# A change to a kernel

A Trainium2 kernel in Tile. Each change is traced through the code before it is run; then its result is given, and at the end why.

## The inputs

From the reference program:

~~~python
D_MODEL = 1024
BATCH = 1
SEQ = 512
DEPTH = 2
POOL_WIDTH = D_MODEL // 4
FOURIER_WIDTH = D_MODEL // 4
ATTN_WIDTH = D_MODEL // 2
POOL_WINDOWS = (2, 4, 8, 16)
N_POOL_GROUPS = len(POOL_WINDOWS)
POOL_GROUP_DIM = POOL_WIDTH // N_POOL_GROUPS
N_FOURIER_GROUPS = 4
FOURIER_GROUP_DIM = FOURIER_WIDTH // N_FOURIER_GROUPS
ATTN_HEADS = 4
ATTN_HEAD_DIM = ATTN_WIDTH // (2 * ATTN_HEADS)
ATTN_V_DIM = 2 * ATTN_HEAD_DIM
Q_BLOCK = 128
D_FF = 2816
IN_COLS = POOL_WIDTH + FOURIER_WIDTH + 3 * ATTN_WIDTH
NORM_EPS = 1e-6
N_MIXERS = 2
N_NSA_LAYERS = (DEPTH + 1) // 2
N_HGRN_LAYERS = DEPTH // 2
NSA_HEADS = 16
NSA_KV_GROUPS = 4
NSA_GROUP_SIZE = NSA_HEADS // NSA_KV_GROUPS
NSA_HEAD_DIM = D_MODEL // NSA_HEADS
NSA_Q_DIM = NSA_HEADS * NSA_HEAD_DIM
NSA_KV_DIM = NSA_KV_GROUPS * NSA_HEAD_DIM
NSA_IN_DIM = NSA_Q_DIM + 6 * NSA_KV_DIM + 3 * NSA_HEADS
CMP_BLOCK = 32
CMP_STRIDE = 16
SEL_BLOCK = 64
N_SELECT = 8
WINDOW = 512
Q_BLOCK_2 = 32
FORCED_SCORE = 1.0e4
def setup_inputs(seed=0):
    out = dict(first_inputs(seed))
    for name, value in second_inputs(seed + 1).items():
        if name != "x":
            out[name + "_2"] = value
    return out
def setup_inputs(seed=0):
    import zlib
    import numpy as np
    out = dict(_drawn_inputs(seed))
    spreads = {}
    factors = {'ada_b_2': 3.345,
     'norm_g_2': 4.691,
     'nsa_q_gain_2': 8.0,
     'nsa_k_gain_2': 8.0,
     'nsa_cmp_pe_2': 8.0,
     'hgrn_lower_bounds_2': 8.0,
     'hgrn_out_gain_2': 8.0}
    for name, (base, spread) in spreads.items():
        noise = np.random.default_rng([zlib.crc32(name.encode()), seed]).standard_normal(out[name].shape)
        drawn = base * np.exp(spread * noise) if base else spread * noise
        out[name] = jnp.asarray(drawn.astype(out[name].dtype))
    for name, factor in factors.items():
        out[name] = (out[name] * factor).astype(out[name].dtype)
    return out
~~~

## The kernel

This version passes the check below. Parts that the changes do not touch are left out, as marked.

~~~python
import math
from contextlib import ExitStack
import numpy as np
import concourse.bass as bass
import concourse.tile as tile
from concourse import mybir
from concourse.masks import make_identity
F32 = mybir.dt.float32
F32R = mybir.dt.float32r
I32 = mybir.dt.int32
AF = mybir.ActivationFunctionType
OP = mybir.AluOpType
AX = mybir.AxisListType
PSUM = bass.MemoryType.PSUM
P = 128
T = 512
D = 1024
KD = D // P
FF = 2816
EPS = 1e-6
DEPTH = 2
NB2 = 24
MRAW = 7
def constants():
# ... lines 25 to 30 left out
    for g in range(2):
        s = slice(64 * g, 64 * g + 64)
        ccs[0, s, s] = np.cos(ang64) * norm
        ccs[1, s, s] = -np.sin(ang64) * norm
    inv = np.zeros((2, P, T))
    for g, w in enumerate((2, 4, 8, 16)):
        left = w // 2
        right = w - 1 - left
        cnt = np.minimum(n + right + 1, T) - np.maximum(n - left, 0)
        inv[g // 2, 64 * (g % 2):64 * (g % 2) + 64] = (1.0 / cnt)[None]
    y = np.arange(7 * P)
    dist = -np.abs(np.arange(P)[:, None] - (y[None, :] - 3 * P))
    z = np.arange(5 * P)
    d = z - (P - 1)
# ... lines 45 to 59 left out
    out = {
        "k_tri": t[:, None] < t[None],
        "k_e128": np.tile(P * np.arange(32), (P, 1)),
        "k_tok": np.concatenate([tok, tok + T], 1) - 2047,
        "k_iota": np.tile(n, (P, 1)),
        "k_lvl": np.tile(np.stack(sm, 1), (4, 1, 1)),
# ... lines 66 to 68 left out
        "k_dft64": ccs,
        "k_inv": inv,
        "k_dist": dist,
    }
    return {k: np.ascontiguousarray(v, dtype=np.float32) for k, v in out.items()}
class Net:
    def __init__(self, tc, ctx, a):
        self.tc, self.nc, self.a = tc, tc.nc, a
        self.ctx = ctx
        self.sb = ctx.enter_context(tc.tile_pool(name="sb", bufs=1))
        self.ps = ctx.enter_context(tc.tile_pool(name="ps", bufs=1, space=PSUM))
        self.dram = ctx.enter_context(tc.tile_pool(name="dram", bufs=1, space=bass.MemoryType.DRAM))
        self.n = 0
        self.raw = {}
        self.routers, self.mods, self.yd, self.ahead = {}, {}, [], False
    def t(self, tag, shape=(P, T), dt=F32, bufs=1, pool=None):
        self.n += 1
        return (pool or self.sb).tile(list(shape), dt, tag=tag, name=f"{tag}_{self.n}", bufs=bufs)
    def p(self, tag, shape=(P, T)):
        self.n += 1
        bufs = {"mm": 3, "at": 3, "tr": 1, "ms": 1}[tag]
        return self.ps.tile(list(shape), F32, tag=tag, name=f"{tag}_{self.n}", bufs=bufs)
    def setup(self):
# ... lines 92 to 111 left out
        for l in range(DEPTH):
            for name in ("ffn1_norm", "mix_norm", "ffn2_norm"):
                put((name, l), a[name][l])
            put(("pool_scale", l), a["pool_scale"][l])
            put(("attn_head_norm", l), a["attn_head_norm"][l])
        put("final_norm", a["final_norm"])
# ... lines 118 to 135 left out
        t, at, _ = self.stacks[-1]
# ... lines 137 to 145 left out
    def flush(self):
        nc = self.nc
        t = self.stacks[-1][0]
        pt = self.p("ms")
        nc.tensor.transpose(pt[:, :P], t, self.ident)
        c = self.t(f"cols{len(self.stacks)}", (P, P))
        nc.vector.tensor_copy(c, pt[:, :P])
        self.stacks[-1][2] = c
    def col(self, name, k=0, n=1):
        i, at = self.col_at[name]
        return self.stacks[i][2][:, at + k:at + k + n]
    def rawtile(self, key, ap, kt, cols):
        if key not in self.raw:
            t = self.t("raw", (P, 2048), bufs=3)
            v = t[:, :kt * cols].rearrange("p (k n) -> p k n", k=kt)
            self.nc.sync.dma_start(v, ap.rearrange("(k p) n -> p k n", p=P))
            self.raw[key] = v
        return self.raw[key]
    def split(self, src, kt, cols):
        nc = self.nc
        hi = self.t("hi", (P, 1024), F32R, bufs=3)[:, :kt * cols].rearrange("p (k n) -> p k n", k=kt)
        lo = self.t("lo", (P, 1024), F32R, bufs=3)[:, :kt * cols].rearrange("p (k n) -> p k n", k=kt)
        nc.scalar.activation(hi, src, AF.Copy)
        nc.vector.tensor_tensor(lo, src, hi, op=OP.subtract)
        return hi, lo
    def wcols(self, name, w, c0, k0=0, kt=KD):
        u = c0 // 256 * 256
        n = min(256, w.shape[1] - u)
        r = self.rawtile((name, u, k0), w[k0 * P:(k0 + kt) * P, u:u + n], kt, n)
        m = min(P, w.shape[1] - c0)
        return self.split(r[:, :, c0 - u:c0 - u + m], kt, m)
    def mm3(self, out, lhs, rhs, first=True, last=True):
        nc = self.nc
        n = len(lhs)
        for k in range(n):
            (lh, ll), (rh, rl) = lhs[k], rhs[k]
            nc.tensor.matmul(out, lh, rh, start=first and k == 0, stop=False)
            nc.tensor.matmul(out, lh, rl, start=False, stop=False)
            nc.tensor.matmul(out, ll, rh, start=False, stop=last and k == n - 1)
    def lin_t(self, out, w, xs, first=True, last=True):
        hi, lo = w
        n = hi.shape[1]
        self.mm3(out, [(hi[:, k, :], lo[:, k, :]) for k in range(n)], xs, first, last)
    def stack(self, f, tag, bufs, pool, scale=None):
        nc = self.nc
        d = self.t("dup", (P, 544), bufs=2)[:, :T]
        for j in range(2):
            nc.sync.dma_start(d[64 * j:64 * j + 64, :], f)
        q = self.t(tag, dt=F32R, bufs=bufs, pool=pool)
        nc.scalar.activation(q, d, AF.Copy)
        nc.gpsimd.tensor_tensor(q[64:, :], d[64:, :], q[64:, :], op=OP.subtract)
        return q
# ... lines 198 to 201 left out
        at = 0
# ... lines 203 to 212 left out
    def score(self, out, q, ks, c, last=True):
        for x in range(2):
            self.nc.tensor.matmul(out, q, ks[x][:, c], start=x == 0, stop=last and x == 1)
    def rsqrt(self, out, src, tag, shape):
        nc = self.nc
        v = self.t(tag + "v", shape, bufs=2)
        h = self.t(tag + "h", shape, bufs=2)
        nc.vector.tensor_scalar(v, src, EPS, None, op0=OP.add)
        nc.vector.tensor_scalar(h.bitcast(I32), v.bitcast(I32), 1, None, op0=OP.arith_shift_right)
        nc.vector.tensor_scalar(out.bitcast(I32), h.bitcast(I32), -1, 0x5F3759DF, op0=OP.mult, op1=OP.add)
        for _ in range(3):
            nc.vector.tensor_tensor(h, out, out, op=OP.mult)
            nc.vector.scalar_tensor_tensor(h, h, -0.5, v, op0=OP.mult, op1=OP.mult)
            nc.vector.scalar_tensor_tensor(out, h, 1.5, out, op0=OP.add, op1=OP.mult)
    def rms_col(self, acc, weight):
        nc = self.nc
        pv = self.p("ms")
        for i in range(4):
            nc.tensor.matmul(pv[:, i:i + 1], acc[:, i * P:i * P + P], weight, start=True, stop=True)
        y = self.t("rcol", (P, 4), bufs=3)
        self.rsqrt(y, pv[:, :4], "rs", (P, 4))
        return y
    def rms_row(self, y, copy=True):
        nc = self.nc
        dg = self.t("tmp", bufs=6)
        for i in range(4):
            nc.vector.tensor_scalar(dg[:, i * P:i * P + P], self.ident, y[:, i:i + 1], None, op0=OP.mult)
        pb = self.p("ms")
        nc.tensor.matmul(pb, self.ones, dg, start=True, stop=True)
        if not copy:
            return pb
        rb = self.t("rb", bufs=2)
        nc.vector.tensor_copy(rb, pb)
        return rb
    def rms(self, acc, weight):
        y = self.rms_col(acc, weight)
        return self.rms_row(y), y
    def parts(self, src, scale, tag, bufs):
        nc = self.nc
        hi = self.t(tag + "h", src.shape, F32R, bufs=bufs)
        lo = self.t(tag + "l", src.shape, F32R, bufs=bufs)
        if scale is None:
            nc.scalar.activation(hi, src, AF.Copy)
            nc.vector.tensor_tensor(lo, src, hi, op=OP.subtract)
        else:
            nc.scalar.activation(hi, src, AF.Copy, scale=scale)
            nc.vector.scalar_tensor_tensor(lo, src, scale, hi, op0=OP.mult, op1=OP.subtract)
        return hi, lo
    def sumsq(self):
        return self.sumsqs((None,))[0]
    def sumsqs(self, gains):
        nc = self.nc
        accs = [None] * len(gains)
        for k in range(KD):
            for j, gain in enumerate(gains):
                s = self.t("tmp", bufs=6)
                nc.scalar.activation(s, self.xT[:, k, :], AF.Square, scale=1.0 if gain is None else self.col(gain, k))
                if accs[j] is None:
                    accs[j] = s
                else:
                    m = self.t("tmp", bufs=6)
                    nc.vector.tensor_tensor(m, accs[j], s, op=OP.add)
                    accs[j] = m
        return accs
    def enter(self, gain):
        xs = [self.parts(self.xT[:, k, :], self.col(gain, k), "x", 8) for k in range(KD)]
        rb, rc = self.rms(self.sumsq(), self.omean)
        return xs, rb, rc
    def load_x(self, x):
        nc = self.nc
        self.xT = self.t("xT", (P, KD, T))
        for i in range(4):
            r = self.t("raw", (P, 2048), bufs=3)[:, :D]
            nc.sync.dma_start(r, x[i * P:i * P + P, :])
            for h in range(2):
                pt = self.p("mm")
                for k in range(4):
                    c = (4 * h + k) * P
                    nc.tensor.transpose(pt[:, k * P:k * P + P], r[:, c:c + P], self.ident)
                nc.vector.tensor_copy(self.xT[:, 4 * h:4 * h + 4, i * P:i * P + P],
                                      pt.rearrange("p (k t) -> p k t", k=4))
    def store_x(self, out):
        nc = self.nc
        for i in range(4):
            r = self.t("raw", (P, 2048), bufs=3)[:, :D]
            for h in range(2):
                pt = self.p("mm")
                for k in range(4):
                    nc.tensor.transpose(pt[:, k * P:k * P + P], self.xT[:, 4 * h + k, i * P:i * P + P], self.ident)
                nc.vector.tensor_copy(r[:, h * T:h * T + T], pt)
            nc.sync.dma_start(out[i * P:i * P + P, :], r)
    def ffn(self, l, name, mod=None):
        nc, a = self.nc, self.a
        wg, wu, wd = (a[f"{name}_w_{s}"][l] for s in ("gate", "up", "down"))
        with self.tc.tile_pool(name=f"{name}{l}", bufs=1) as pool:
            bg = iter(())
            if mod is not None:
                bg = self.modulation(*mod, pool)
            xs, rb, _ = self.enter((f"{name}_norm", l))
            for c0, c1 in ((0, 6), (6, 12), (12, 18), (18, 22)):
                acts = []
                for f in range(c0, c1):
                    pg = self.p("mm")
                    self.lin_t(pg, self.wcols((name, l, "g"), wg, f * P), xs)
                    pu = self.p("mm")
                    self.lin_t(pu, self.wcols((name, l, "u"), wu, f * P), xs)
                    g = self.t("g", bufs=2, pool=pool)
                    nc.vector.tensor_tensor(g, pg, rb, op=OP.mult)
                    s = self.t("s", bufs=2, pool=pool)
                    nc.scalar.activation(s, g, AF.Silu)
                    u = self.t("u", bufs=2, pool=pool)
                    nc.vector.tensor_tensor(u, pu, rb, op=OP.mult)
                    nc.vector.tensor_tensor(u, s, u, op=OP.mult)
                    hi = self.t("ah", dt=F32R, bufs=8, pool=pool)
                    lo = self.t("al", dt=F32R, bufs=8, pool=pool)
                    nc.scalar.activation(hi, u, AF.Copy)
                    nc.vector.tensor_tensor(lo, u, hi, op=OP.subtract)
                    acts.append((hi, lo))
                    next(bg, None)
                for d in range(KD):
                    next(bg, None)
                    pd = self.p("mm")
                    self.lin_t(pd, self.wcols((name, l, "d"), wd, d * P, c0, c1 - c0), acts)
                    nc.vector.scalar_tensor_tensor(self.xT[:, d, :], pd, 0.5, self.xT[:, d, :],
                                                   op0=OP.mult, op1=OP.add)
            for _ in bg:
                pass
    def lam(self, l, lam_init):
        nc, a = self.nc, self.a
        v = self.t("tmp", bufs=6)[:, :256].rearrange("p (i d) -> p i d", i=4)
        for i, s in enumerate(("lam_q1", "lam_k1", "lam_q2", "lam_k2")):
            src = a[s][l]
            nc.sync.dma_start(v[:, i, :], bass.AP(src.tensor, src.offset, [[0, P], [1, 64]]))
        e = self.t("lame", (P, 2), bufs=1)
        j = self.t("tmp", bufs=6)[:, :64]
        for i in range(2):
            nc.vector.tensor_tensor_reduce(j, v[:, 2 * i, :], v[:, 2 * i + 1, :], 1.0, 0.0, OP.mult, OP.add,
                                           accum_out=e[:, i:i + 1])
        nc.scalar.activation(e, e, AF.Exp)
        n = self.t("lam", (P, 1), bufs=2)
        nc.vector.tensor_tensor(n, e[:, 1:2], e[:, 0:1], op=OP.subtract)
        nc.vector.tensor_scalar(n, n, -lam_init, None, op0=OP.add)
        return n
    def mixer(self, l):
        nc, a = self.nc, self.a
        w = a["w_in"][l]
        lam_init = 0.8 - 0.6 * math.exp(-0.3 * l)
        with self.tc.tile_pool(name=f"mix{l}", bufs=1) as pool:
            xs, rb, rc = self.enter(("mix_norm", l))
            nlam = self.lam(l, lam_init)
            dist = self.t("dist", (P, 7 * P), dt=F32R, pool=pool)
            dr = self.t("raw", (P, 2048), bufs=3)[:, :7 * P]
            nc.sync.dma_start(dr, a["k_dist"])
            nc.scalar.activation(dist, dr, AF.Copy)
            ys = [None] * 8
            v = self.t("v", (P, 4, T), pool=pool)
            heads = []
            for h in range(4):
                qk = []
                for s, c0, sc in (("q", 512, 0.125), ("k", 1024, 1.0)):
                    pt = self.p("mm")
                    self.lin_t(pt, self.wcols(("w_in", l), w, c0 + h * P), xs)
                    f = self.t("tmp", bufs=6)
                    nc.vector.scalar_tensor_tensor(f, pt, sc, rb, op0=OP.mult, op1=OP.mult)
                    for j in range(2):
                        r = slice(64 * j, 64 * j + 64)
                        if s == "q":
                            qk.append(self.stack(f[r], "qs", 4, pool))
                        else:
                            qk.append(self.double([f[r]], "kd", 4, pool))
                heads.append(qk)
                if h == 1:
                    for c in range(2):
                        self.mix_tok(("v", l, c), w, 1536 + 256 * c, xs, rc, v[:, :, 256 * c:256 * c + 256])
                if h >= 1:
                    self.diff_head(l, h - 1, heads[h - 1], dist, nlam, pool, v, ys, lam_init)
            self.diff_head(l, 3, heads[3], dist, nlam, pool, v, ys, lam_init)
            f = self.t("f", (P, 4, 256), pool=pool)
            self.mix_tok(("f", l), w, 256, xs, rc, f)
            self.fourier(l, f, pool, ys)
            self.pool_mix(l, w, xs, rb, pool, ys)
            wo = a["w_out"][l]
            for d in range(KD):
                pd = self.p("mm")
                self.lin_t(pd, self.wcols(("w_out", l), wo, d * P), ys)
                nc.vector.tensor_tensor(self.xT[:, d, :], pd, self.xT[:, d, :], op=OP.add)
    def mix_tok(self, key, w, c0, xs, rc, out, scale=1.0):
        nc = self.nc
        n = 256
        r = self.rawtile(key, w[:, c0:c0 + n], KD, n)
        wp = []
        for k in range(0, KD, 4):
            hi, lo = self.split(r[:, k:k + 4, :], 4, n)
            wp += [(hi[:, j, :], lo[:, j, :]) for j in range(4)]
        for i in range(4):
            pt = self.p("mm")
            lhs = [(h[:, i * P:i * P + P], o[:, i * P:i * P + P]) for h, o in xs]
            self.mm3(pt[:, :n], lhs, wp)
            nc.scalar.activation(out[:, i, :], pt[:, :n], AF.Copy, scale=scale if rc is None else rc[:, i:i + 1])
    def diff_head(self, l, h, qk, dist, nlam, pool, v, ys, lam_init):
        nc = self.nc
        slope = 2.0 ** (-8.0 * (h + 1) / 4)
        sid = self.t("sid", (P, P), dt=F32R, bufs=2, pool=pool)
        nc.scalar.activation(sid, self.ident, AF.Copy, scale=slope)
        at = self.t("attnT", (P, 4, T), bufs=1, pool=pool)
        for i in range(4):
            qs = slice(i * P, i * P + P)
            st = self.t("st", (P, 6), bufs=3, pool=pool)
            pr = []
            for j in range(2):
                s = self.p("at")
                self.score(s, qk[j][:, qs], qk[2 + j], slice(0, T), False)
                nc.tensor.matmul(s, sid, dist[:, (3 - i) * P:(3 - i) * P + T], start=False, stop=True)
                nc.vector.tensor_reduce(st[:, j:j + 1], s, axis=AX.X, op=OP.max, negate=True)
                e = self.t("e", bufs=4, pool=pool)
                nc.scalar.activation(e, s, AF.Exp, bias=st[:, j:j + 1], accum_out=st[:, 2 + j:3 + j])
                pr.append(e)
            nc.vector.reciprocal(st[:, 4:6], st[:, 2:4])
            nc.vector.tensor_tensor(st[:, 5:6], st[:, 5:6], nlam, op=OP.mult)
            nc.vector.tensor_scalar(pr[1], pr[1], st[:, 5:6], None, op0=OP.mult)
            nc.vector.scalar_tensor_tensor(pr[0], pr[0], st[:, 4:5], pr[1], op0=OP.mult, op1=OP.add)
            pt = self.p("tr")
            for k in range(4):
                nc.tensor.transpose(pt[:, k * P:k * P + P], pr[0][:, k * P:k * P + P], self.ident)
            nc.scalar.activation(at[:, :, qs], pt.rearrange("p (k t) -> p k t", k=4), AF.Copy)
        po = self.p("ms")
        for k in range(4):
            nc.tensor.matmul(po, v[:, k, h * P:h * P + P], at[:, k, :], start=k == 0, stop=k == 3)
        o = self.t("tmp", bufs=6)
        nc.scalar.activation(o, po, AF.Copy)
        sq = self.t("tmp", bufs=6)
        nc.scalar.activation(sq, o, AF.Square)
        rb = self.rms_row(self.rms_col(sq, self.ohead), False)
        g = self.t("hg", (P, 1), bufs=2, pool=pool)
        nc.vector.tensor_scalar(g, self.col(("attn_head_norm", l), h), 1.0 - lam_init, None, op0=OP.mult)
        nc.vector.scalar_tensor_tensor(o, o, g, rb, op0=OP.mult, op1=OP.mult)
        ys[4 + h] = self.parts(o, None, "x", 8)
    def fourier(self, l, f, pool, ys):
        nc, a = self.nc, self.a
        cs = self.t("ccs", (P, 2, P), pool=pool)
        nc.sync.dma_start(cs, a["k_dft64"].rearrange("s p n -> p s n"))
        fw = self.t("fw", (P, 2, 256), pool=pool)
        nc.sync.dma_start(fw, a["fourier_w"][l].rearrange("(k p) n -> p k n", p=P))
        tabs = []
        for s in range(2):
            r = self.t("raw", (P, 2048), bufs=3).rearrange("p (k n) -> p k n", k=4)
            nc.sync.dma_start(r, a["k_dft"][s].rearrange("(k p) n -> p k n", p=P))
            tabs.append(r)
        yt = []
        for c in range(2):
            py = self.p("ms")
            for s in range(2):
                pa = self.p("mm")
                for k in range(4):
                    nc.tensor.matmul(pa, f[:, k, c * P:c * P + P], tabs[s][:, k, :], start=k == 0, stop=k == 3)
                m = self.t("tmp", bufs=6)
                nc.scalar.activation(m, pa, AF.Copy)
                nc.tensor.matmul(py, cs[:, s, :], m, start=s == 0, stop=s == 1)
            y = self.t("tmp", bufs=6)
            nc.scalar.activation(y, py, AF.Copy)
            yt.append(y)
        for c in range(2):
            po = self.p("ms")
            for k in range(2):
                nc.tensor.matmul(po, fw[:, k, c * P:c * P + P], yt[k], start=k == 0, stop=k == 1)
            ys[2 + c] = self.parts(po, None, "x", 8)
    def pool_mix(self, l, w, xs, rb, pool, ys):
        nc, a = self.nc, self.a
        B = 8
        for c in range(2):
            bd = self.t("pw", (P, P), bufs=2, pool=pool)
            nc.vector.memset(bd, 0.0)
            for g in range(2):
                s = slice(64 * g, 64 * g + 64)
                nc.sync.dma_start(bd[s, s], a["pool_w"][l, 2 * c + g])
            inv = self.t("raw", (P, 2048), bufs=3)[:, :T]
            nc.sync.dma_start(inv, a["k_inv"][c])
            pt = self.p("mm")
            self.lin_t(pt, self.wcols(("w_in", l), w, c * P), xs)
            av = self.t("pa", (P, T + 2 * B), bufs=1, pool=pool)
            b = self.t("pb", (P, T + 2 * B), bufs=1, pool=pool)
            d = self.t("pd", (P, T + 2 * B), bufs=1, pool=pool)
            nc.vector.memset(av, 0.0)
            nc.vector.memset(b, 0.0)
            nc.vector.memset(d, 0.0)
            nc.vector.tensor_tensor(av[:, B:B + T], pt, rb, op=OP.mult)
            def add(o, i, r, dl, dr, e):
                lo, n = B - e, T + 2 * e
                nc.vector.tensor_tensor(o[r, lo:lo + n], i[r, lo + dl:lo + dl + n], i[r, lo + dr:lo + dr + n], op=OP.add)
            al, up = slice(0, P), slice(64, P)
            add(b, av, al, -1, 0, 7)
            if c == 0:
                add(d, b, up, -1, 1, 0)
                res = ((b, slice(0, 64)), (d, up))
            else:
                add(d, b, al, -1, 1, 6)
                add(b, d, al, -2, 2, 4)
                add(d, b, up, -4, 4, 0)
                res = ((b, slice(0, 64)), (d, up))
            m = self.t("tmp", bufs=6)
            for src, r in res:
                nc.vector.tensor_tensor(m[r, :], src[r, B:B + T], inv[r, :], op=OP.mult)
            nc.vector.tensor_tensor(m, m, av[:, B:B + T], op=OP.subtract)
            po = self.p("ms")
            nc.tensor.matmul(po, bd, m, start=True, stop=True)
            ys[c] = self.parts(po, self.col(("pool_scale", l), c), "x", 8)
    def final(self):
        nc = self.nc
        rb, _ = self.rms(self.sumsq(), self.omean)
        for k in range(KD):
            nc.vector.scalar_tensor_tensor(self.xT[:, k, :], self.xT[:, k, :], self.col("final_norm", k), rb,
                                           op0=OP.mult, op1=OP.mult)
    def final_enter(self, l, s):
        nc = self.nc
        m = self.mods[l, s]
        g = self.t("fgain", (P, KD))
        nc.vector.tensor_tensor(g, m[:, 24:32], self.col("final_norm", 0, KD), op=OP.mult)
        pv = self.p("ms")
        for j, acc in enumerate(self.sumsqs((None, "final_norm"))):
            for i in range(4):
                nc.tensor.matmul(pv[:, 4 * j + i:4 * j + i + 1], acc[:, i * P:i * P + P], self.omean, start=True, stop=True)
        y, z = (self.t("rcol", (P, 4), bufs=3) for _ in range(2))
        v = self.t("fms", (P, 4))
        self.rsqrt(y, pv[:, :4], "rs", (P, 4))
        nc.vector.tensor_tensor(v, pv[:, 4:8], y, op=OP.mult)
        nc.vector.tensor_tensor(v, v, y, op=OP.mult)
        self.rsqrt(z, v, "rs", (P, 4))
        nc.vector.tensor_tensor(z, z, y, op=OP.mult)
        rz = self.rms_row(z)
        ry = self.rms_row(y)
        xs = [self.modulate(k, g[:, k:k + 1], rz, m[:, k:k + 1]) for k in range(KD)]
        for k in range(KD):
            nc.vector.scalar_tensor_tensor(self.xT[:, k, :], self.xT[:, k, :], self.col("final_norm", k), ry,
                                           op0=OP.mult, op1=OP.mult)
        return xs
    def modulate(self, k, gain, rb, shift):
        nc = self.nc
        h = self.t("tmp", bufs=6)
        nc.vector.scalar_tensor_tensor(h, self.xT[:, k, :], gain, rb, op0=OP.mult, op1=OP.mult)
        hi = self.t("xh", (P, T), F32R, bufs=8)
        lo = self.t("xl", (P, T), F32R, bufs=8)
        nc.scalar.activation(hi, h, AF.Identity, bias=shift)
        nc.vector.scalar_tensor_tensor(lo, h, shift, hi, op0=OP.add, op1=OP.subtract)
        return hi, lo
    def modulation(self, l, s, pool):
        nc, a = self.nc, self.a
        if not hasattr(self, "cond"):
            self.cond = self.t("cond", (P, KD))
            nc.scalar.activation(self.cond, self.col("c", 0, KD), AF.Silu)
        w = a["ada_w_2"][l, s]
        m = self.t(f"mod{l}{s}", (P, 32))
        self.mods[l, s] = m
        for c in range(3):
            acc = self.t("macc", (P, 1024), bufs=1, pool=pool)
            for k in range(KD):
                r = self.t("araw", (P, 1024), bufs=2, pool=pool)
                nc.sync.dma_start(r, w[k * P:(k + 1) * P, c * 1024:(c + 1) * 1024])
                cd = self.cond[:, k:k + 1]
                if k == 0:
                    nc.vector.tensor_scalar(acc, r, cd, None, op0=OP.mult)
                else:
                    nc.vector.scalar_tensor_tensor(acc, r, cd, acc, op0=OP.mult, op1=OP.add)
                yield
            pm = self.p("ms")
            for k in range(KD):
                nc.tensor.matmul(pm[:, k:k + 1], acc[:, k * P:k * P + P], self.ones[:, :1], start=True, stop=True)
            i = (l * 2 + s) * 24 + 8 * c
            nc.vector.tensor_tensor(m[:, 8 * c:8 * c + 8], pm[:, :8], self.col("ada_b", i, 8), op=OP.add)
            yield
        nc.vector.scalar_tensor_tensor(m[:, 24:32], m[:, 8:16], 1.0, self.col("norm_g", (l * 2 + s) * 8, 8),
                                       op0=OP.add, op1=OP.mult)
    def enter2(self, l, s, rb=None):
        m = self.mods[l, s]
        if rb is None:
            rb, _ = self.rms(self.sumsq(), self.omean)
        return [self.modulate(k, m[:, 24 + k:25 + k], rb, m[:, k:k + 1]) for k in range(KD)]
    def add_gated(self, name, wo, ys, m, l):
        nc = self.nc
        pl = self.p("tr") if l in self.routers else None
        for d in range(KD):
            pd = self.p("mm")
            self.lin_t(pd, self.wcols((name,), wo, d * P), ys)
            if d and pl is not None:
                self.logits(pl, l, d - 1)
            nc.vector.scalar_tensor_tensor(self.xT[:, d, :], pd, m[:, 16 + d:17 + d], self.xT[:, d, :],
                                           op0=OP.mult, op1=OP.add)
        return pl
    def logits(self, pl, l, k):
        for i in range(4):
            self.nc.tensor.matmul(pl[:, 20 * i:20 * i + 20], self.xT[:, k, i * P:i * P + P], self.routers[l][0][:, k, :],
                                  start=k == 0 and i == 0, stop=k == KD - 1 and i == 3)
    def bias_line(self):
        nc, a = self.nc, self.a
        hot = self.t("raw", (P, 2048), bufs=3)[:33, :5 * P]
        nc.sync.dma_start(hot, a["k_hot"])
        rel = self.t("rel", (33, 16))
        nc.vector.memset(rel, 1.0)
        nc.sync.dma_start(rel[:32, :], a["rel_bias_2"])
        line = self.t("raw", (P, 2048), bufs=3)[:16, :5 * P]
        for c0, n in ((0, T), (T, P)):
            pt = self.p("ms")
            nc.tensor.matmul(pt[:16, :n], rel, hot[:, c0:c0 + n], start=True, stop=True)
            nc.vector.tensor_copy(line[:, c0:c0 + n], pt[:16, :n])
        self.line = self.dram.tile([16, 5 * P], F32, name="line_d")
        nc.sync.dma_start(self.line, line)
    def expand(self, y, pool):
        nc = self.nc
        rx = self.t("tmp", bufs=6).rearrange("p (i j d) -> p i j d", i=4, j=2)
        nc.vector.tensor_copy(rx, y.rearrange("p (i j) -> p i j", j=2).unsqueeze(3).to_broadcast([P, 4, 2, 64]))
        pt = self.p("tr")
        for i in range(4):
            nc.tensor.matmul(pt[:, i * P:i * P + P], rx[:, i].rearrange("p j d -> p (j d)"), self.ident,
                             start=True, stop=True)
        return pt
    def half_norm(self, fs, pool):
        nc = self.nc
        pv = self.p("ms")
        n = 8 * len(fs)
        for c, f in enumerate(fs):
            sq = self.t("tmp", bufs=6)
            nc.scalar.activation(sq, f, AF.Square)
            for i in range(4):
                nc.tensor.matmul(pv[:, 8 * c + 2 * i:8 * c + 2 * i + 2], sq[:, i * P:i * P + P], self.ohalf,
                                 start=True, stop=True)
        y = self.t("hn", (P, n), bufs=2, pool=pool)
        self.rsqrt(y, pv[:, :n], "hn", (P, n))
        return [y[:, 8 * c:8 * c + 8] for c in range(len(fs))]
    def nsa(self, xs):
        nc, a = self.nc, self.a
        m = self.mods[0, 0]
        w = a["nsa_w_in_2"][0]
        key = ("nsa_in",)
        ys = []
        with self.tc.tile_pool(name="nsa", bufs=1) as pool:
            kf = []
            for c0 in (1536, 2048):
                for c in range(2):
                    pt = self.p("mm")
                    self.lin_t(pt, self.wcols(key, w, c0 + c * P), xs)
                    f = self.t("kf", bufs=4, pool=pool)
                    nc.scalar.activation(f, pt, AF.Copy)
                    kf.append(f)
            for c, y in enumerate(self.half_norm(kf, pool)):
                rb = self.expand(y, pool)
                nc.vector.scalar_tensor_tensor(kf[c], kf[c], self.col("ks_gain" if c < 2 else "kw_gain"), rb,
                                               op0=OP.mult, op1=OP.mult)
            with self.tc.tile_pool(name="cmp", bufs=1) as cpool:
                kch, vc = self.compress(w, xs, pool, cpool)
            if (0, 1) in self.mods:
                self.router(0)
            vs = self.t("vs", (P, 4, 256), pool=pool)
            vw = self.t("vw", (P, 4, 256), pool=pool)
            self.mix_tok(("nsa", "vs"), w, 1792, xs, None, vs)
            self.mix_tok(("nsa", "vw"), w, 2304, xs, None, vw)
            pt = self.p("mm")
            self.lin_t(pt[:48, :], self.wcols(key, w, 2560), xs)
            gl = self.t("tmp", bufs=6)
            nc.scalar.activation(gl[:48, :], pt[:48, :], AF.Copy)
# ... lines 671 to 675 left out
            qg = self.t("qg", (P, 1), pool=pool)
            nc.vector.tensor_scalar(qg, self.col("q_gain"), 0.125, None, op0=OP.mult)
            qf = []
            for g in range(4):
                qs = []
                for c in range(2):
                    pt = self.p("mm")
                    self.lin_t(pt, self.wcols(key, w, (2 * g + c) * P), xs)
                    f = self.t("qf", bufs=8, pool=pool)
                    nc.scalar.activation(f, pt, AF.Copy)
# ... lines 686 to 690 left out
            with self.tc.tile_pool(name="att", bufs=1) as apool:
                self.fill(apool)
                for g in range(4):
# ... lines 694 to 696 left out
                    for t in range(2 * g, 2 * g + 2):
                        q = [self.stack(qf[t][64 * j:64 * j + 64], "qs", 4, apool) for j in range(2)]
                        self.nsa_pair(t, q, ks, kw, vs, vw, vc, gates, pool, apool, ys)
            ys = [self.parts(o, None, "x", 8) for o in ys]
        return self.add_gated("nsa_out", a["nsa_w_out_2"][0], ys, m, 0)
    def compress(self, w, xs, pool, cpool):
        nc, a = self.nc, self.a
        out = []
        for s in range(2):
            k2 = self.t("k2", (P, 4, T), bufs=1, pool=cpool)
            for c in range(2):
                pt = self.p("mm")
                self.lin_t(pt, self.wcols(("nsa_in",), w, 1024 + 256 * s + c * P), xs)
                f = self.t("tmp", bufs=6)
                nc.scalar.activation(f, pt, AF.Copy)
# ... lines 712 to 724 left out
            for i in range(16):
                nc.tensor.matmul(pp[:64, :1], w1[:, i, :], self.col("pe", 16 * s + i), start=i == 0, stop=i == 15)
            b = self.t("cb", (64, 1), bufs=2, pool=pool)
            nc.vector.tensor_copy(b, pp[:64, :1])
            act = self.t("tmp", bufs=6)[:64, :124]
            nc.scalar.activation(act, pc[:64, :124], AF.Silu, bias=b)
            if s == 0:
# ... lines 732 to 743 left out
                nc.vector.scalar_tensor_tensor(kn[:, :, :31], kc.rearrange("p (g n) -> p g n", g=4),
                                               self.col("kc_gain")[:64], y.rearrange("p (g n) -> p g n", g=4),
                                               op0=OP.mult, op1=OP.mult)
                out.append(kn)
# ... lines 748 to 754 left out
        return out
    def nsa_pair(self, t, q, ks, kw, vs, vw, vc, gates, qpool, pool, ys):
        nc = self.nc
        g = t // 2
        toep = []
        self.turn = 2 * t
        for j in range(2):
# ... lines 762 to 764 left out
            toep.append(b)
        po = self.p("tr")
        for i in range(4):
            n, ncmp = (i + 1) * P, 8 * (i + 1) - 1
# ... lines 769 to 823 left out
            for j in range(2):
                nc.tensor.matmul(po[64 * j:64 * j + 64, cs], vc[:ncmp, g, :], tc_[:ncmp, j * P:j * P + P],
                                 start=True, stop=False)
            for b0 in range(0, len(blocks), 4):
# ... lines 828 to 835 left out
                for x, (j, src, v) in enumerate(blocks[b0:b0 + 4]):
                    nc.tensor.matmul(po[64 * j:64 * j + 64, cs], v, tb[:, x * P:x * P + P], start=False,
                                     stop=b0 + x >= len(blocks) - 2)
        o = self.t("qf", bufs=8, pool=qpool)
        nc.scalar.activation(o, po, AF.Copy)
        ys.append(o)
    def hgrn_ahead(self):
        w = self.a["hgrn_w_in_2"][0]
        self.rawtile((("hgrn_in",), 1024, 0), w[:, 1024:1280], KD, 256)
        self.rawtile((("hgrn_in",), 0, 0), w[:, 0:256], KD, 256)
        self.rawtile(("hgrn", "v", 0), w[:, 2048:2304], KD, 256)
        self.ahead = self.wcols(("hgrn_in",), w, 1024), self.wcols(("hgrn_in",), w, 0)
    def hgrn(self, rb=None):
# ... lines 849 to 851 left out
        key = ("hgrn_in",)
        ys = []
        with self.tc.tile_pool(name="hgrn", bufs=1) as pool:
            xs = self.enter2(1, 0, rb)
            df = self.t("lbd", (P, 8), pool=pool)
            nc.vector.tensor_tensor(df, self.col("bounds", 8, 8), self.col("bounds", 0, 8), op=OP.subtract)
            lb = self.t("lb", (P, 8), pool=pool)
            nc.scalar.activation(lb, df, AF.Sigmoid, scale=-1.0)
            hl = self.t("hl", (P, 2, 8), pool=pool)
            for j, c in enumerate((0.5, -0.5)):
                nc.vector.tensor_scalar(hl[:, j, :], lb, 1.0 - 2.0 ** -24, c, op0=OP.min, op1=OP.mult)
            og = self.t("og", (P, 1), pool=pool)
            nc.vector.tensor_scalar(og, self.col("out_gain"), 0.5, None, op0=OP.mult)
            lvl = self.t("lvl", (P, 6, 32), pool=pool)
            nc.sync.dma_start(lvl, a["k_lvl"])
# ... lines 867 to 873 left out
            def proj(c0, first=None):
                pt = self.p("mm")
                self.lin_t(pt, first or self.wcols(key, w, c0), xs)
                th = self.t("tmp", bufs=6)
                nc.scalar.activation(th, pt, AF.Tanh, scale=0.5)
                return pt, th
            first, self.ahead = self.ahead or (None, None), False
            for p in range(4):
                ks, qs = [], []
                f = self.t("f", (P, 2, T), bufs=1, pool=pool)
                for h in (2 * p, 2 * p + 1):
                    _, th = proj(1024 + h * P, None if h else first[0])
                    k = self.t("k", bufs=4, pool=pool)
                    nc.scalar.activation(k, th, AF.Identity, scale=hl[:, 1, h:h + 1], bias=hl[:, 0, h:h + 1])
                    ks.append(k)
                    nc.scalar.activation(f[:, h % 2, :], k, AF.Copy, scale=-1.0, bias=1.0)
                lf = self.t("lf", (P, 2, T), bufs=1, pool=pool)
                nc.scalar.activation(lf, f, AF.Ln)
# ... lines 892 to 896 left out
                v = self.t("v", (P, 4, 256), bufs=2, pool=pool)
                self.mix_tok(("hgrn", "v", 2 * p), w, 2048 + 2 * p * P, xs, None, v, 0.5)
                for j in range(2):
                    h = 2 * p + j
                    cum = self.t("cum", bufs=3, pool=pool)
                    nc.vector.tensor_tensor_scan(cum, scan, lf[:, j, :], 0.0, op0=OP.mult, op1=OP.add)
                    if h == 1 and (1, 1) in self.mods:
                        self.router(1)
                    ys.append(self.hgrn_head(qs[j], ks[j], f[:, j, :], cum, v[:, :, j * P:j * P + P], ats[j], lvl, og, pool))
                for j in range(2):
                    h = 2 * p + j
                    pt, th = proj(3072 + h * P)
                    nc.vector.scalar_tensor_tensor(th, th, 1.0, pt, op0=OP.add, op1=OP.mult)
                    nc.vector.tensor_tensor(ys[h], ys[h], th, op=OP.mult)
            ys = [self.parts(y, None, "x", 8) for y in ys]
        return self.add_gated("hgrn_out", a["hgrn_w_out_2"][0], ys, m, 1)
    def hgrn_head(self, q, k, f, cum, v, at, lvl, og, pool):
        nc = self.nc
        ad = self.t("ad", (P, 4, 32), bufs=2, pool=pool)
        nc.gpsimd.memset(ad, 0.0)
        def mask(i, pg):
            nc.vector.copy_predicated(ad, lvl[:, i:i + 1, :].to_broadcast([P, 4, 32]).bitcast(I32),
                                      pg[:, :P].rearrange("p (c t) -> p c t", c=4))
        def small(pg, lhs, rhs):
            for x in range(16):
                r = slice(32 * x, 32 * x + 32)
                nc.tensor.matmul(pg[32 * (x % 4):32 * (x % 4) + 32, 32 * (x // 4):32 * (x // 4) + 32],
                                 lhs[:, r], rhs[:, r], start=True, stop=True)
# ... lines 925 to 932 left out
        for i, b in enumerate((64, 32, 16, 8, 4, 2)):
            n = T // (2 * b)
            shape = [P, n, b]
            def half(t, j):
                return t.rearrange("p (n h b) -> p n h b", h=2, b=b)[:, :, j, :]
            cm = cum.rearrange("p (n c) -> p n c", c=2 * b)[:, :, b - 1:b]
            e = self.t("lv", bufs=4, pool=pool)
            if b == 64:
                neg = self.t("neg", (P, 4), bufs=2, pool=pool)
                nc.vector.tensor_scalar(neg, cm.rearrange("p n c -> p (n c)"), -1.0, None, op0=OP.mult)
                for c in range(4):
                    nc.scalar.activation(half(e, 0)[:, c], half(cum, 0)[:, c], AF.Exp, scale=-1.0, bias=cm[:, c])
                    nc.scalar.activation(half(e, 1)[:, c], half(cum, 1)[:, c], AF.Exp, bias=neg[:, c:c + 1])
            else:
# ... lines 947 to 980 left out
        for c in range(3):
            cs = slice(c * P, c * P + P)
            nc.scalar.activation(lk[:, cs], cum[:, cs], AF.Exp, scale=-1.0, bias=cum[:, c * P + P - 1:c * P + P])
        nc.vector.tensor_tensor(lk[:, :3 * P], k[:, :3 * P], lk[:, :3 * P], op=OP.mult)
        pk = self.p("at")
# ... lines 986 to 988 left out
        nc.scalar.activation(kt, pk[:, :3 * P], AF.Copy)
        po = self.p("tr")
        st = None
        for c in range(4):
            cs = slice(c * P, c * P + P)
            nc.tensor.matmul(po[:, cs], v[:, c, :], at[:, c, :], start=True, stop=c == 0)
            if c:
                nc.tensor.matmul(po[:, cs], st, qi[:, cs], start=False, stop=True)
            if c < 3:
                pu = self.p("ms")
# ... lines 999 to 1005 left out
        o = self.t("y", bufs=8, pool=pool)
        nc.scalar.activation(o, po, AF.Copy)
        sq = self.t("tmp", bufs=6)
        nc.scalar.activation(sq, o, AF.Square)
        rb = self.rms_row(self.rms_col(sq, self.ohead), False)
        nc.vector.scalar_tensor_tensor(o, o, og, rb, op0=OP.mult, op1=OP.mult)
        return o
    def fill(self, pool):
        nc = self.nc
        self.yd = [self.dram.tile([2 * T, D], F32, name=f"yd{l}") for l in range(DEPTH)]
        z = self.t("zero", (P, D), pool=pool)
        nc.gpsimd.memset(z, 0.0)
        for y in self.yd:
            for i in range(8):
                nc.sync.dma_start(y[i * P:(i + 1) * P, :], z)
# ... lines 1021 to 1036 left out
    def first_max(self, x, m, pool, out):
        v = self.nc.vector
        e, c = (self.t(n, (P, 4, 4), bufs=2, pool=pool) for n in ("fme", "fmc"))
        v.tensor_tensor(e, x, m.unsqueeze(2).to_broadcast([P, 4, 4]), op=OP.is_equal)
        v.tensor_tensor_scan(c.rearrange("p i e -> p (i e)"), self.seg, e.rearrange("p i e -> p (i e)"), 0.0,
                             op0=OP.mult, op1=OP.add)
        v.scalar_tensor_tensor(out, c, 1.0, e, op0=OP.is_equal, op1=OP.mult)
# ... lines 1044 to 1046 left out
        def t(name, *shape):
            return self.t(name, (P,) + shape, bufs=1, pool=pool)
# ... lines 1049 to 1089 left out
        v.tensor_scalar(nb, cnt, float(P), None, op0=OP.is_gt)
# ... lines 1091 to 1097 left out
        slot, s, spk = t("slot", 4, 16), t("slots", 8), t("spk", 2, 4, 16)
        v.scalar_tensor_tensor(slot, rank3, float(P), x.unsqueeze(1).to_broadcast([P, 4, 16]), op0=OP.is_ge, op1=OP.mult)
        v.tensor_tensor(slot, slot, rank3, op=OP.add)
        v.tensor_tensor(slot, slot, e128[:, :16].unsqueeze(1).to_broadcast([P, 4, 16]), op=OP.add)
        v.tensor_tensor(spk, hots, slot.unsqueeze(1).to_broadcast([P, 2, 4, 16]), op=OP.mult)
        v.tensor_reduce(s, spk.rearrange("p k i e -> p (k i) e"), axis=AX.X, op=OP.add)
        si = self.t("si", (P, 2, 8), I32, bufs=1, pool=pool)
        pb = t("pb", 2, 8)
# ... lines 1106 to 1150 left out
        of = t("of", 8)
# ... lines 1152 to 1162 left out
    def moe(self, l, pl):
# ... lines 1164 to 1167 left out
        with self.tc.tile_pool(name=f"moe{l}", bufs=1) as pool:
# ... lines 1169 to 1185 left out
            hd = self.dram.tile([T, D], F32, name=f"hd{l}")
            yd = self.yd[l]
            for i in range(4):
                ht = self.t("ye", (P, D), bufs=2, pool=pool)
                for x in range(2):
                    pt = self.p("mm")
                    for k in range(4):
                        c = 4 * x + k
                        nc.tensor.matmul(pt[:, k * P:k * P + P], self.xT[:, c, i * P:i * P + P], dg[:, c * P:c * P + P],
                                         start=True, stop=True)
                    nc.scalar.activation(ht[:, x * T:x * T + T], pt, AF.Copy, scale=y[:, i:i + 1])
                nc.gpsimd.tensor_tensor(ht, ht, sr, op=OP.add)
                nc.sync.dma_start(hd[i * P:i * P + P, :], ht)
# ... lines 1199 to 1229 left out
    def more(self, j, oi, ti, tf, ws, iota, xe, hd, w, m, pool):
        nc = self.nc
        ci = self.t("oci", (P, 1), I32, pool=pool)
        nc.vector.tensor_copy(ci, ti[:, bass.ds(j + 16, 1)])
        cf = self.t("ocf", (P, 2), pool=pool)
        nc.vector.tensor_copy(cf[:, 0:1], tf[:, bass.ds(j + 16, 1)])
        nc.vector.tensor_copy(cf[:, 1:2], ws[:, bass.ds(j + 16, 1)])
        ec = self.t("oe", (1, 1), I32, pool=pool)
        nc.vector.tensor_copy(ec, oi[0:1, bass.ds(j, 1)])
        e = nc.values_load(ec[0:1, 0:1], engines=[mybir.EngineType.SP], min_val=0, max_val=15)
        ye = self.expert(xe, ci, cf[:, 1:2], hd, [x[bass.ds(e, 1)].rearrange("e k n -> (e k) n") for x in w], pool, True)
        self.add_rows(ye, cf[:, 0:1], iota, m)
# ... lines 1242 to 1254 left out
    def mraw(self, pool):
        x = self.turn
        self.turn += 1
        return self.t("raw", (P, 2048), bufs=3) if x % (3 + MRAW) < 3 and not self.ahead else self.t("mraw", (P, 2048), bufs=MRAW, pool=pool)
    def mpiece(self, w, k0, c0, pool):
        t = self.mraw(pool).rearrange("p (k n) -> p k n", k=4)
        self.nc.sync.dma_start(t, w[k0 * P:(k0 + 4) * P, c0:c0 + T].rearrange("(k p) n -> p k n", p=P))
        return t
    def mparts(self, w, k0, c0, pool):
        nc = self.nc
        r = self.mpiece(w, k0, c0, pool)
        out = []
        if not self.ahead:
            hi, lo = (self.t(n, (P, 1024), F32R, bufs=3).rearrange("p (k n) -> p k n", k=2) for n in ("hi", "lo"))
            nc.scalar.activation(hi, r[:, :2, :], AF.Copy)
            nc.vector.tensor_tensor(lo, r[:, :2, :], hi, op=OP.subtract)
            out = [(hi[:, z, :], lo[:, z, :]) for z in range(2)]
        return out + [self.parts(r[:, z, :], None, "x", 8) for z in range(len(out), 4)]
    def expert(self, xe, tcol, scale, hd, ws, pool, parts=False):
        nc = self.nc
        w1, w3, w2 = ws
# ... lines 1276 to 1290 left out
        for w in (w1, w3):
            po = self.p("mm")
            for k0 in (0, 4):
                wp = self.mparts(w, k0, 0, pool)
                self.mm3(po, xp[k0:k0 + 4], wp, k0 == 0, k0 == 4)
            ph.append(po)
        s = self.t("tmp", bufs=6)
        nc.scalar.activation(s, ph[0], AF.Silu)
# ... lines 1299 to 1306 left out
        ap = [(hi[:, k * P:k * P + P], lo[:, k * P:k * P + P]) for k in range(4)]
        ye = self.t("ye", (P, D), bufs=2, pool=pool) if not parts else [self.t(n, (P, 1024), F32R, bufs=3) for n in ("hi", "lo")]
        for c in range(2):
            po = self.p("mm")
            self.mm3(po, ap, self.mparts(w2, 0, c * T, pool))
            if not parts:
                nc.scalar.activation(ye[:, c * T:c * T + T], po, AF.Copy, scale=scale)
            else:
                cs = slice(c * T, c * T + T)
                nc.scalar.activation(ye[0][:, cs], po, AF.Copy, scale=scale)
                nc.vector.scalar_tensor_tensor(ye[1][:, cs], po, scale, ye[0][:, cs], op0=OP.mult, op1=OP.subtract)
        return ye
ALL = ("ffn1_0", "mix_0", "ffn2_0", "ffn1_1", "mix_1", "ffn2_1", "final", "nsa_0", "moe_0", "hgrn_1", "moe_1")
def body(ctx, tc, a, out, stages=ALL):
# ... lines 1321 to 1325 left out
    if len(ffns) < len(need):
        with tc.tile_pool(name="mod", bufs=1) as pool:
# ... lines 1328 to 1331 left out
    rb = None
    for s in stages:
# ... lines 1334 to 1349 left out
        else:
# ... lines 1351 to 1355 left out
            if not net.yd:
                with tc.tile_pool(name="zero", bufs=1) as pool:
# ... lines 1358 to 1360 left out
def kernel(**inputs):
# ... lines 1362 to 1368 left out
    for k, v in given.items():
        arrays[f"in_{k}_dram"] = v
        aps[k] = nc.dram_tensor(f"in_{k}_dram", v.shape, mybir.dt.from_np(v.dtype), kind="ExternalInput").ap()
    out = nc.dram_tensor("out_0_dram", (T, D), F32, kind="ExternalOutput").ap()
# ... lines 1373 to 1377 left out
~~~

## The check

Each version is built for the chip and then run in the instruction-level simulator with its race detector on. The run must end, and the outputs must be finite and agree with the reference within bounds. A version can fail by a data race, a semaphore race, a deadlock, NaN or inf, wrong values, a read of memory that it has not written, or a refusal by the build. The simulator fills memory that was never written with NaN and refuses most reads of bytes that still belong to an earlier tile. Tile gives a tile its slot at its first write; tiles of one tag take their slots in the order in which the code first writes them, while other ready work may be reordered; a deadlock over slots is found when the kernel is built.

## Change 1, to the kernel above

~~~diff
--- before.py
+++ after.py
@@ -384,13 +384,15 @@
                 if h == 1:
                     for c in range(2):
                         self.mix_tok(("v", l, c), w, 1536 + 256 * c, xs, rc, v[:, :, 256 * c:256 * c + 256])
+                if h == 2:
+                    self.pool_mix(l, w, xs, rb, pool, ys)
                 if h >= 1:
                     self.diff_head(l, h - 1, heads[h - 1], dist, nlam, pool, v, ys, lam_init)
-            self.diff_head(l, 3, heads[3], dist, nlam, pool, v, ys, lam_init)
             f = self.t("f", (P, 4, 256), pool=pool)
             self.mix_tok(("f", l), w, 256, xs, rc, f)
+            ys[:2] = [self.parts(y, None, "x", 8) for y in ys[:2]]
+            self.diff_head(l, 3, heads[3], dist, nlam, pool, v, ys, lam_init)
             self.fourier(l, f, pool, ys)
-            self.pool_mix(l, w, xs, rb, pool, ys)
             wo = a["w_out"][l]
             for d in range(KD):
                 pd = self.p("mm")
@@ -515,7 +517,9 @@
             nc.vector.tensor_tensor(m, m, av[:, B:B + T], op=OP.subtract)
             po = self.p("ms")
             nc.tensor.matmul(po, bd, m, start=True, stop=True)
-            ys[c] = self.parts(po, self.col(("pool_scale", l), c), "x", 8)
+            o = self.t("po", bufs=2, pool=pool)
+            nc.scalar.activation(o, po, AF.Copy, scale=self.col(("pool_scale", l), c))
+            ys[c] = o
     def final(self):
         nc = self.nc
         rb, _ = self.rms(self.sumsq(), self.omean)
~~~

### Trace

1. The diff, hunk by hunk.
   - Hunk 1, first addition: `pool_mix` now runs at `h == 2`, before `diff_head` 1. It touches tags raw (3 slots), hi and lo (3 each), pw, pa, pb, pd, tmp and PSUM tags mm and ms.
   - Hunk 1, moves: `f` and its `mix_tok` precede `diff_head` 3. Two `parts` calls for `ys[:2]` (tags xh and xl, 8 slots each) are added there. The old `pool_mix` call is removed.
   - Hunk 2: the result of `pool_mix` goes to a new tile, tag "po", two slots of [128, 512] F32 in the mixer pool, written by ScalarE from PSUM.

2. Operands of hunk 2. `nc.scalar.activation(o, po, AF.Copy, scale=self.col(...))` has a [128, 1] scale, a PSUM input and an SBUF output. The Trainium skill's ScalarE page allows a per-partition pointer scale and PSUM reads. `o` is written for c = 0 and c = 1 before `parts` reads `ys[:2]`. Two slots serve two tiles, and the growth is 4 KiB per partition.

3. Do the xh and xl slots still turn over? `enter` fills all eight with `xs`. The ninth to sixteenth tiles are now, in order, `ys[4]`, `ys[5]`, `ys[6]`, `ys[0]`, `ys[1]`, `ys[7]`, `ys[2]`, `ys[3]`. The last reader of `xs` is `mix_tok` for `f`. While the first three wait, each head's `o` holds one of six tmp slots; three remain for `f`, `sq`, `dg` and `m`. The ms bank is free then, since `o` is already multiplied by `rb`. Nothing before `mix_tok` needs an xh slot except those parked tiles, so this tag drains.

4. Which raw tiles are live when `pool_mix` starts? `wcols` rounds with `u = c0 // 256 * 256`, and `rawtile` caches by `(name, u, k0)`.
   - h = 0: q at c0 = 512 loads u = 512; k at 1024 loads u = 1024.
   - h = 1: c0 = 640 and 1152 reuse those two, their last reads. Then come the two v tiles, last read in their `mix_tok`.
   - h = 2: c0 = 768 loads u = 768; c0 = 1280 loads u = 1280.
   - h = 3: c0 = 896 and 1408 reuse u = 768 and u = 1280.
   
   So both h = 2 tiles have readers beyond `pool_mix`, and two of three raw slots stay held until h = 3.

5. The raw tiles of `pool_mix`, c = 0. First `inv = self.t("raw", ...)` is written by `nc.sync.dma_start(inv, a["k_inv"][c])`; it takes the third slot. Then `self.wcols(("w_in", l), w, c * P)` has u = 0, a key not yet cached, so a fourth raw tile is needed. Which of the three can be released?
   - `inv` is read in `tensor_tensor(m[r, :], src[r, B:B + T], inv[r, :], ...)`. Its `src` comes from `av`, `av` from `pt`, and `pt` from the matmuls on the u = 0 tile. It cannot be released before the tile that waits for it.
   - u = 768 is released after the q split of h = 3.
   - u = 1280 is released after the k split of h = 3.

6. Can the scheduler run the h = 3 splits early, since other ready work may be reordered? `split` writes new tiles of tags hi and lo. In code order the pool c = 0 hi and lo tiles come before those of h = 3, and tiles of one tag are first written in that order. The pool hi tile is `nc.scalar.activation(hi, src, AF.Copy)` with `src` in the u = 0 raw tile. So h = 3's hi waits for pool's hi, pool's hi waits for the u = 0 load, and that load waits for a slot that only h = 3's split or `inv` would free. The cycle is closed on every schedule.

7. Could the u = 0 load go before `inv`? Both carry tag raw, and `inv` is written first in the code, so it takes its slot first. In the old placement u = 768 and u = 1280 had no reader left by then, and inv0, u = 0 and inv1 fitted three slots. `double` is partly unseen, but any raw use there could only add demand.

8. Remaining places. The rcol tile `rc` lives until `mix_tok` of `f`, one of three slots, with the heads cycling through the other two. `rb` is read earlier than before. Neither adds a fault.

9. Weighing: the raw tag needs four live tiles with three slots in the first mixer layer, and the hi/lo order blocks the only escape. This is certain and is met while the kernel is built, ahead of any value. The forecast is a deadlock over slots.

Verdict before the run: it deadlocks (chance of passing: 4 in 100).

### Result

The version deadlocked.

~~~text
DeadlockException: Deadlock detected!
Tile pa_652_3548 (needed by I-3551, InstMemset from kernel.py::497) is waiting for a slot of tag 'pa' of pool 'mix0' (bufs=1); all of that tag's slots are held by pa_641_3496.
Tile pb_653_3549 (needed by I-3552, InstMemset from kernel.py::498) is waiting for a slot of tag 'pb' of pool 'mix0' (bufs=1); all of that tag's slots are held by pb_642_3497.
Tile pd_654_3550 (needed by I-3553, InstMemset from kernel.py::499) is waiting for a slot of tag 'pd' of pool 'mix0' (bufs=1); all of that tag's slots are held by pd_643_3498.
Tile raw_638_3466 (needed by I-3467, InstDMACopy from kernel.py::161) is waiting for a slot of tag 'raw' of pool 'sb' (bufs=3); all of that tag's slots are held by raw_616_3368, raw_625_3413, raw_636_3463.
Tile xh_613_3363 (needed by I-3365, InstActivation from kernel.py::255) is waiting for a slot of tag 'xh' of pool 'sb' (bufs=8); all of that tag's slots are held by xh_476_2704, xh_478_2708, xh_480_2712, xh_482_2716, xh_484_2720, xh_486_2724, xh_488_2728, xh_490_2732.
Tile hg_801_4209 (needed by I-4210, InstTensorScalarPtr from kernel.py::449) is waiting for a slot of tag 'hg' of pool 'mix0' (bufs=2); all of that tag's slots are held by hg_693_3706, hg_749_3940.
Tile attnT_715_3803 (needed by I-3828, InstActivation from kernel.py::439) is waiting for a slot of tag 'attnT' of pool 'mix0' (bufs=1); all of that tag's slots are held by attnT_659_3569.
Tile tr_727_3848 (needed by I-3849, InstMatmult from kernel.py::438) is waiting for a slot of tag 'tr' of pool 'ps' (bufs=1); all of that tag's slots are held by tr_721_3823.
If the tiles on a line above must be live at the same time, raise bufs= for their tag or give some of them another tag.
  line 1377, in kernel: with tile.TileContext(nc) as tc, ExitStack() as ctx:
~~~

## Trying a fix

Steps 4 to 6 found this: `raw_638` is the u = 0 load, and its holders `raw_616`, `raw_625` and `raw_636` are u = 768, u = 1280 and `inv` for c = 0. The repair must let u = 0 take its slot before `inv`, and moving `inv` below the projection does so without more space.

~~~diff
--- before.py
+++ after.py
@@ -488,8 +488,8 @@
                 s = slice(64 * g, 64 * g + 64)
                 nc.sync.dma_start(bd[s, s], a["pool_w"][l, 2 * c + g])
+            pt = self.p("mm")
+            self.lin_t(pt, self.wcols(("w_in", l), w, c * P), xs)
             inv = self.t("raw", (P, 2048), bufs=3)[:, :T]
             nc.sync.dma_start(inv, a["k_inv"][c])
-            pt = self.p("mm")
-            self.lin_t(pt, self.wcols(("w_in", l), w, c * P), xs)
             av = self.t("pa", (P, T + 2 * B), bufs=1, pool=pool)
             b = self.t("pb", (P, T + 2 * B), bufs=1, pool=pool)
~~~

With u = 0 in the third raw slot, `inv` for c = 0 waits for its release. Its last reader is the c = 1 split, which needs only hi and lo slots and can run before the c = 0 sums. `inv` for c = 1 then follows. The patch adds no bytes. The remaining risks are the parked xh tiles, the three heads' tmp slots, and the 4 KiB of "po", whose room cannot be checked against the left-out lines. Chance of passing: 83 in 100.

The patched version passed the check.

The run confirms that the reordered load removes the deadlock and that the remaining slot demands drain when the kernel is built; the patched version was not run on a chip. It cures the fault and keeps the whole change. "The repair must let u = 0 take its slot before `inv`" is too strong: a separate tag for `inv`, at the cost of space, would also break the cycle. Given up is loading `inv` for c = 0 alongside u = 0.

## Why change 1 failed

The deciding rule is Tile's: a tile keeps its slot until its last reader is done, and tiles of one tag are first written in code order. A tile must therefore not take the last slot of a tag ahead of a load that its own reader waits for, where no other holder of that tag can be released without that load. Before the change the position of `pool_mix` after all heads protected the same `inv` line.

On a chip. The build stops while the instructions are being ordered, so no program exists and nothing reaches a chip.

The trace in hindsight. Steps 4 to 6 decided it and hold; the message confirms the three holders and the waiting load.

The `xh_613` line of the message is `ys[4]` waiting behind `xs`, as step 3 expected; in the patched version that tag drains.

No deciding step rested on a left-out line; step 7 set `double` aside as partly unseen.

To carry over. When a block is moved between two uses of tiles whose tag it shares, count the slots of that tag still held there, and check whether freeing one must wait for the block's own loads, also by way of another tag's first-write order.
